# A change to a kernel

A Trainium2 kernel in raw Bass. Each change is traced through the code before it is run; then its result is given, and at the end why.

## The inputs

From the reference program:

~~~python
D_MODEL = 2048
BATCH = 1
SEQ = 1024
DEPTH = 1
D_MIX = D_MODEL
D_CONV = D_MIX // 2
CONV_GROUPS = 8
CONV_WIDTH = 31
D_SSD = D_MIX - D_CONV
SSD_HEAD_DIM = 64
SSD_HEADS = D_SSD // SSD_HEAD_DIM
SSD_GROUPS = 2
SSD_STATE = 128
SSD_CONV_WIDTH = 4
SSD_CHUNK = 128
SSD_XBC = D_SSD + 2 * SSD_GROUPS * SSD_STATE
D_IN_TOTAL = 2 * D_CONV + D_SSD + SSD_XBC + SSD_HEADS
N_EXPERTS = 32
N_EXPERT_GROUPS = 8
EXPERTS_PER_GROUP = N_EXPERTS // N_EXPERT_GROUPS
TOP_K = 2
D_EXPERT = 512
MOE_BLOCK = 128
EPS = 1e-6
kernel_name = "hymba_conformer_ssd_grouped_moe_adaln"
_drawn_inputs = setup_inputs
def setup_inputs(seed: int = 0) -> dict:
    key = jax.random.key(seed)
    ks = jax.random.split(key, 26)
    f32 = jnp.float32
    n = lambda k, s, sc: jax.random.normal(k, s, f32) * sc
    gn = SSD_GROUPS * SSD_STATE
    dt0 = jnp.exp(jax.random.uniform(ks[13], (DEPTH, SSD_HEADS), f32)
                  * (np.log(0.1) - np.log(1e-3)) + np.log(1e-3))
    return {
        "x": n(ks[0], (BATCH, SEQ, D_MODEL), 1.0),
        "c": n(ks[1], (BATCH, D_MODEL), 1.0),
        "w_mod": n(ks[2], (DEPTH, D_MODEL, 6 * D_MODEL), 0.5 * D_MODEL ** -0.5),
        "b_mod": n(ks[3], (DEPTH, 6 * D_MODEL), 0.02),
        "norm1_w": 1.0 + n(ks[4], (DEPTH, D_MODEL), 0.02),
        "w_in": n(ks[5], (DEPTH, D_MODEL, D_IN_TOTAL), D_MODEL ** -0.5),
        "conv_dw_w": n(ks[6], (DEPTH, CONV_WIDTH, D_CONV), CONV_WIDTH ** -0.5),
        "conv_dw_b": n(ks[7], (DEPTH, D_CONV), 0.02),
        "conv_ln_w": 1.0 + n(ks[8], (DEPTH, D_CONV), 0.02),
        "conv_ln_b": n(ks[9], (DEPTH, D_CONV), 0.02),
        "ssd_conv_w": n(ks[10], (DEPTH, SSD_CONV_WIDTH, SSD_XBC), SSD_CONV_WIDTH ** -0.5),
        "ssd_conv_b": n(ks[11], (DEPTH, SSD_XBC), 0.02),
        "a_log": jnp.log(jax.random.uniform(ks[12], (DEPTH, SSD_HEADS), f32, 1.0, 16.0)),
        "dt_bias": dt0 + jnp.log(-jnp.expm1(-dt0)),
        "d_skip": 1.0 + n(ks[14], (DEPTH, SSD_HEADS), 0.02),
        "ssd_norm_w": 1.0 + n(ks[15], (DEPTH, D_SSD), 0.02),
        "w_out": n(ks[16], (DEPTH, D_MIX, D_MODEL), D_MIX ** -0.5),
        "norm2_w": 1.0 + n(ks[17], (DEPTH, D_MODEL), 0.02),
        "w_router": n(ks[18], (D_MODEL, N_EXPERTS), D_MODEL ** -0.5),
        "router_bias": n(ks[19], (N_EXPERTS,), 0.01),
        "w_gate": n(ks[20], (DEPTH, N_EXPERTS, D_MODEL, D_EXPERT), D_MODEL ** -0.5),
        "w_up": n(ks[21], (DEPTH, N_EXPERTS, D_MODEL, D_EXPERT), D_MODEL ** -0.5),
        "w_down": n(ks[22], (DEPTH, N_EXPERTS, D_EXPERT, D_MODEL), D_EXPERT ** -0.5),
        "final_norm_w": 1.0 + n(ks[23], (D_MODEL,), 0.02),
    }
def setup_inputs(seed=0):
    import zlib
    import numpy as np
    out = dict(_drawn_inputs(seed))
    spreads = {}
    factors = {'norm1_w': 3.723,
     'conv_dw_b': 13.842,
     'conv_ln_w': 21.635,
     'conv_ln_b': 23.286,
     'ssd_conv_b': 10.229,
     'd_skip': 51.264,
     'ssd_norm_w': 18.681,
     'final_norm_w': 8.13,
     'norm2_w': 4.422}
    for name, (base, spread) in spreads.items():
        noise = np.random.default_rng([zlib.crc32(name.encode()), seed]).standard_normal(out[name].shape)
        drawn = base * np.exp(spread * noise) if base else spread * noise
        out[name] = __import__('jax').numpy.asarray(drawn.astype(out[name].dtype))
    for name, factor in factors.items():
        out[name] = (out[name] * factor).astype(out[name].dtype)
    return out
~~~

## The kernel

This version passes the check below. Parts that the changes do not touch are left out, as marked.

~~~python
from contextlib import ExitStack
import numpy as np
import concourse.bass as bass
from concourse import mybir
F32 = mybir.dt.float32
U32 = mybir.dt.uint32
I32 = mybir.dt.int32
F32R = mybir.dt.float32r
ALU = mybir.AluOpType
ACT = mybir.ActivationFunctionType
X = mybir.AxisListType.X
ds = bass.ds
P = 128
D = 2048
KT = D // P
SEQ = 1024
TT = SEQ // P
# ... lines 18 to 22 left out
XBC = DS + 4 * P
XT = XBC // P
# ... lines 25 to 27 left out
E = 32
G = 8
FE = 512
FT = FE // P
BLK = 64
EG = E // G
PACK, SHIFT = 4, 6
MAX_ITEMS = 2 * SEQ // BLK + E - 1
NI = MAX_ITEMS + 3
EPS = 1e-6
BIG = 1e30
V_TAP, V_CB, V_LNW, V_LNB, V_STAP, V_SB, V_SNW, V_D, NV = 0, 31, 32, 33, 34, 38, 39, 40, 41
class Order:
    def __init__(self, eng, sem, base=0):
        self.eng, self.sem, self.base, self.n = eng, sem, base, 0
# ... lines 43 to 46 left out
def hybrid_layer(nc, x, c, w_mod, b_mod, norm1_w, w_in, conv_dw_w, conv_dw_b, conv_ln_w, conv_ln_b,
# ... lines 48 to 52 left out
    def scratch(name, shape, dt=F32):
        return nc.dram_tensor(name, shape, dt, kind="Internal").ap()
    ycv_d = scratch("ycv_d", (CT, P, SEQ))
    zs_d = scratch("zs_d", (CT, P, SEQ))
    xbc_d = scratch("xbc_d", (XT, P, SEQ))
    cst_d = scratch("cst_d", (TT * H, P))
    modp_d = scratch("modp_d", (7, P, 1024))
    modr_d = scratch("modr_d", (2, D))
    modg_d = scratch("modg_d", (P, D // 2))
# ... lines 62 to 67 stand in the diff
        assert name not in sems
        sems[name] = nc.alloc_semaphore(name=name)
        return sems[name]
    def retire_semaphores():
        nc.clear_and_free_semaphores(list(sems.values()))
# ... lines 73 to 78 left out
    def bcast(v, n):
        return row_of(v).broadcast_to((P, n))
    with top:
        ps = top.enter_context(nc.psum_tensor("ps", [P, 8 * 512], F32))
        ident = sb(top, "ident", [P, P])
        ones = sb(top, "ones", [P, P])
        mean_at = nc.sbuf_base
        sb(top, "mean", [P, P])
        tri_at = nc.sbuf_base
        tri = sb(top, "tri", [P, P])
        tris = sb(top, "tris", [P, P])
        epsc = sb(top, "epsc", [P, 1])
        vecs_at = nc.sbuf_base
# ... lines 92 to 94 left out
        gw = sb(top, "gw", [P, TT, 2])
# ... lines 96 to 106 left out
        with ExitStack() as st:
# ... lines 108 to 227 left out
            def evacuate_x(eng, copy, j, done):
                for q in range(4):
                    eng.wait_ge(s_xtr, 4 * j + q + 1)
                    at = xt_bank(4 * j + q)
                    copy(hT[:, 4 * q:4 * q + 4, j * P:(j + 1) * P],
                         ps[:, at:at + 512].rearrange("p (a b) -> p a b", b=P)).then_inc(done, 1)
# ... lines 234 to 263 left out
            BANK_Y, BANK_O, BANK_X, BANK_C, BANK_T = 0, 1024, 2048, 3072, 3584
# ... lines 265 to 286 left out
            def ssd_sync(sp):
# ... lines 288 to 302 left out
                sp.wait_ge(s_xs, 16 * (XT - 1))
# ... lines 304 to 309 left out
                sp.wait_ge(s_xs, 16 * XT)
# ... lines 311 to 315 left out
                sp.wait_ge(s_cb, XT)
# ... lines 317 to 342 left out
            def pe_diag(pe, j):
# ... lines 344 to 347 left out
                for g in range(2):
                    pe.wait_ge(s_m, 2 * j + g + 1)
                    for q in range(4 * g, 4 * g + 4):
                        at = BANK_Y + q * P
# ... lines 352 to 379 left out
            def ssd_tensor(pe):
                pe.wait_ge(s_pad, XT)
# ... lines 382 to 399 left out
            def ssd_scalar(act):
# ... lines 401 to 425 left out
                def round_y(j, g):
                    act.wait_ge(s_ytr, 2 * j + g + 1)
                    act.activation(toks(0, g, j), tiles(ps[:, BANK_T:BANK_T + 512]), ACT.Copy).then_inc(s_hi, 1)
# ... lines 429 to 453 left out
            def ssd_vector(dve):
                def mask(j):
# ... lines 456 to 458 left out
                    dve.tensor_tensor(cbm[:], ps[:, BANK_C:BANK_C + 2 * P].rearrange("p (g l) -> p g l", g=2),
                                      tri[:, None, :].broadcast_to((P, 2, P)), ALU.mult).then_inc(s_cbm, 1)
                    dve.wait_ge(s_cbm, j + 1)
                    for g in range(2):
                        dve.wait_ge(s_ee, 2 * j + g + 1)
                        e = ee[:, j % 3, 8 * g:8 * g + 8, :]
                        dve.tensor_tensor(e, e, cbm[:, g:g + 1, :].broadcast_to((P, 8, P)), ALU.mult).then_inc(s_m, 1)
# ... lines 466 to 522 left out
            with nc.Block() as block:
                @block.sync
                def _(sp):
# ... lines 526 to 566 left out
                def _(pool):
                    pool.memset(vrow[:], 0.0).then_inc(s_vz, 1)
                    pool.memset(ident[:], 0.0).then_inc(s_const, 1)
                    pool.memset(ones[:], 1.0).then_inc(s_const, 1)
                    pool.memset(tri[:], 1.0).then_inc(s_const, 1)
                    pool.memset(tris[:], 1.0).then_inc(s_const, 1)
# ... lines 573 to 674 left out
                def _(pe):
# ... lines 676 to 690 left out
                    def mod_columns(part):
                        pe.wait_ge(s_mrow, part + 1)
                        for a in range(PT):
                            at = sum_bank(part) + 2 * a
                            last = pe.matmul(ps[:, at:at + 2], mrows[:, a * P:(a + 1) * P], pick[:], start=True, stop=True)
                        last.then_inc(s_mcol, 1)
                    for j in range(TT):
                        pe.wait_ge(s_xn, j + 1)
                        for q in range(4):
                            wait_xt_bank_free(pe, 4 * j + q - 6)
                            for a in range(4):
                                t = 4 * q + a
                                at = xt_bank(4 * j + q) + a * P
# ... lines 704 to 821 left out
                def _(act):
# ... lines 823 to 881 left out
                    act.activation(meanr[:], ones[:], ACT.Copy, scale=1.0 / P).then_inc(s_mr, 1)
# ... lines 883 to 905 left out
                    for i in range(1, NB):
# ... lines 907 to 938 left out
                        else:
                            act.wait_ge(s_cb, XT)
                            act.activation(xc[:, 0, xbc_tile(XT - 1), :], acc[:, 0:P], ACT.Silu).then_inc(s_x6, 1)
# ... lines 942 to 1042 left out
                def _(dve):
# ... lines 1044 to 1085 left out
                    dve.tensor_copy(vecs[:, :, 0:V_D], ps[:, 3584:3584 + XT * V_D].rearrange("p (a b) -> p a b", b=V_D)).then_inc(s_colv, 1)
# ... lines 1087 to 1152 left out
                    def cs_copies():
                        dve.wait_ge(s_cs0, 1)
                        flat = lambda a: a.rearrange("p j h -> p (j h)")
                        dve.tensor_copy(flat(dx[5]), ps[:, 3328:3456]).then_inc(s_csr, 1)
                        dve.tensor_copy(flat(dx[6]), ps[:, 3072:3200]).then_inc(s_csr, 1)
                        dve.tensor_copy(flat(dx[0]), ps[:, 3200:3328]).then_inc(s_csr, 1)
# ... lines 1159 to 1203 left out
        with ExitStack() as st:
# ... lines 1205 to 1214 left out
            assert nc.sbuf_base <= wro_at
            gslot_at = wro_at + 3 * 512 * 4
            gslot = nc.alloc_sbuf_tensor_at("gslot", [P, 2, 512], F32, offset=gslot_at)
            assert gslot_at + 2 * 512 * 4 <= 229368
            xb = nc.alloc_sbuf_tensor_at("xb", [P, TT // 2, D], F32, offset=ys_off)
            mod_in = nc.alloc_sbuf_tensor_at("mod_in", [P, 5, KT], F32, offset=mean_at)
            mod_scale = nc.alloc_sbuf_tensor_at("mod_scale", [P, 2, KT // 2], F32, offset=mean_at + 5 * KT * 4)
            mod_shift = nc.alloc_sbuf_tensor_at("mod_shift", [P, 2, KT // 2], F32, offset=mean_at + 6 * KT * 4)
            x1T = nc.alloc_sbuf_tensor_at("x1T", [P, D], F32, offset=yc_at + 12 * D)
            wr = nc.alloc_sbuf_tensor_at("wr", [P, KT, E], F32, offset=mslot_at)
            wrs = nc.alloc_sbuf_tensor_at("wrs", [P, KT, E], F32, offset=mslot_at + KT * E * 4)
            wrb = nc.alloc_sbuf_tensor_at("wrb", [P, KT, E], F32, offset=gslot_at)
            v_at = (vecs_at + 31) // 32 * 32
            sqj = nc.alloc_sbuf_tensor_at("sqj", [P, 512], mybir.dt.bfloat16, offset=v_at)
            lsb = nc.alloc_sbuf_tensor_at("lsb", [P, TT // 2, E], F32, offset=v_at + 1024)[:]
            lgt = nc.alloc_sbuf_tensor_at("lgt", [P, P], F32, offset=tri_at)
            lgl = nc.alloc_sbuf_tensor_at("lgl", [P, TT // 2, P], F32, offset=yc_at + 12 * D)
# ... lines 1232 to 1238 stand in the diff
            PIECES = 2 * HALF
            flat = lambda a: a.rearrange("p a b -> p (a b)")
            small = flat(da[:])
            ssq2, std2, rst2 = small[:, 0:TT], small[:, TT:2 * TT], small[:, 2 * TT:3 * TT]
            scol, bcol, crow = small[:, 32:32 + KT], small[:, 48:48 + KT], small[:, 64:64 + E]
            mcol = flat(dtt[:])
# ... lines 1245 to 1257 left out
            s_wor, s_wos, s_wou = sem("w_out_rounded"), sem("w_out_split"), sem("w_out_used")
# ... lines 1259 to 1271 left out
            KORD = list(range(CT, 2 * CT)) + list(range(CT))
# ... lines 1273 to 1308 left out
            def load(sp, o, m):
# ... lines 1310 to 1313 left out
                if m < 8:
                    half, t0 = k_tile(q, 0)
                    src = we_gu[kind][visit(o), half, :, t0:t0 + 4, :].rearrange("c t f -> c (t f)")
                    sp.dma_start(ring[:, s, :], src).then_inc(s_we[m], 16)
                else:
                    assert m % 2 == 0 and slot(o, m + 1) == s + 1
# ... lines 1320 to 1322 left out
            def place(name, shape, dt=F32, at=None):
                if at is None:
                    at = place_at[0]
                    place_at[0] += (int(np.prod(shape[1:])) * 4 + 31) // 32 * 32
                return nc.alloc_sbuf_tensor_at(name, shape, dt, offset=ys_off + at)
            KB = 1024
            ring = place("ring", [P, NSLOT, D], F32, 0)
# ... lines 1330 to 1339 stand in the diff
            place_at[0] = NSLOT * 8 * KB
            gix, gws, grs = place("gix", [P, NI], U32), place("gws", [P, NI]), place("grs", [P, NI])
            tix, oixc, pace = place("tix", [P, 1], U32), place("oixc", [P, 1], U32), place("pace", [P, 1])
# ... lines 1343 to 1348 stand in the diff
            pace2 = nc.alloc_sbuf_tensor_at("pace2", [P, 1], F32, offset=tri_at + 480)
            assert NI * 4 <= 384
            TEMP_END = NSLOT * 8 + 17
            g2row = place("g2row", [P, HALF_ROW], F32, TEMP_END * KB)
            xrow = place("xrow", [P, HALF_ROW], F32, (TEMP_END + 4) * KB)
            xT_at = place_at[0]
            xT = place("xT", [P, KT // 2, 2, BLK])
            orow = place("orow", [P, HALF_ROW])
            gsl, hb = place("gsl", [P, FE // 2]), place("hb", [P, FE // 2])
            hidT = place("hidT", [P, 2, 2, BLK])
            xs = place("xs", [P, HALF_ROW])
            assert place_at[0] <= TEMP_END * KB
            place_at[0] = xT_at
            def t3(name, a, b=None):
                return place(name, [P, a] if b is None else [P, a, b])
            def choice_tiles(half):
                big, group, row = [P, HT, E], [P, HT, G], [P, HT]
                names = [("sgm", big), ("sel", big), ("msk", big), ("wv", big), ("q1", group), ("q2", group), ("q3", group),
                         ("q4", group), ("gs", group), ("keep", group), ("r1", row), ("r2", row)]
                if half == 0:
                    names += [("oa", big), ("ob", big)]
# ... lines 1370 to 1393 stand in the diff
            s_its, o_p5 = sem("items_stored"), sem("p5_order")
            s_gp, s_g2 = sem("g2_partials_loaded"), sem("g2_summed")
# ... lines 1396 to 1401 stand in the diff
            s_dt = [sem(f"down_part_done{t}") for t in range(FT)]
            s_xm = sem("rows_scaled")
            s_xz, s_tix, s_oixc, s_xr2, s_xt2, s_xT = (
                sem("rows_zeroed"), sem("row_index_ready"), sem("out_index_ready"), sem("rows_loaded"),
# ... lines 1406 to 1417 left out
            BANK_ID, BANK_T = 1024, 2560
            def last_item(eng):
                return eng.value_load(nitems_d[0:1, 0:1], min_val=E - 1, max_val=MAX_ITEMS - 1)
            def item_before_last(eng):
                return eng.value_load(nitems_d[0:1, 3 + E // PACK:4 + E // PACK], min_val=E - 2, max_val=MAX_ITEMS - 2)
# ... lines 1423 to 1426 left out
            with nc.Block() as block:
# ... lines 1428 to 1436 left out
                def logits(pe, j, ts=range(KT), part=0):
                    pe.wait_ge(s_xe, group(j, ts[-1] // 4) + 1)
                    at = lcols(j, part)
# ... lines 1440 to 1443 left out
                def logit_parts(pe, j):
                    late = j >= HT
                    pe.wait_ge(s_xe, group(TT - 1, 2) + 1 if late else group(j, 3) + 1)
# ... lines 1447 to 1467 left out
                def block_end(eng, b, j):
                    if j < HT - 1:
                        eng.wait_ge(s_oa, (HT - 1) * b + j + 1)
                    else:
                        eng.wait_ge(s_wou, KT * (b + 1))
# ... lines 1473 to 1513 left out
                def _(sp):
                    for g in range(PIECES):
# ... lines 1516 to 1531 left out
                        if g == HALF + 2:
                            sp.wait_ge(s_wou, HALF)
# ... lines 1534 to 1536 left out
                    sp.wait_ge(s_wou, PIECES)
# ... lines 1538 to 1556 left out
                    sp.wait_ge(s_its, 16)
# ... lines 1558 to 1582 left out
                def _(pool):
# ... lines 1584 to 1588 left out
                    pool.wait_ge(s_wou, 3)
# ... lines 1590 to 1597 left out
                    for j in range(HT, TT):
                        pool.wait_ge(s_wou, HALF + 1 + 4 * (j - HT))
# ... lines 1600 to 1602 left out
                    for j in range(HT):
                        pool.wait_ge(s_wou, HALF + 16 + 4 * j)
                        pool.wait_ge(s_res, 12 + j + 1)
                        pool.dma_start(h2_d[j * P:(j + 1) * P, :], x1_tile(j)).then_inc(s_h2s[j], 16)
                        pool.dma_start(x1_d[j * P:(j + 1) * P, :], x1_tile(j)).then_inc(s_x1[j], 16)
                    pool.wait_ge(s_wou, HALF + 44)
                    pool.iota(i128[:], [[1, P]], base=0, channel_multiplier=0).then_inc(s_io, 1)
                    pool.iota(ip[:], [[0, 1]], base=0, channel_multiplier=1).then_inc(s_io, 1)
# ... lines 1611 to 1623 stand in the diff
                        pool.tensor_tensor(pace[:], ones[:, 0:1], ones[:, 0:1], ALU.mult)
                        pool.indirect_dma_start(out=xrow[:], out_offset=None, in_=h2_half,
                                                in_offset=bass.IndirectOffsetOnAxis(ap=tix[:], axis=0),
                                                bounds_check=x_rows, oob_is_err=False).then_inc(s_xr2, 16)
                    def scatter(i):
                        pool.wait_ge(s_or, i + 1)
                        pool.tensor_copy(oixc[:], gix[:, ds(i, 1)]).then_inc(s_oixc, 1)
                        pool.wait_ge(s_oixc, i + 1)
                        pool.tensor_tensor(pace[:], ones[:, 0:1], ones[:, 0:1], ALU.mult)
                        pool.indirect_dma_start(out=x1_half,
# ... lines 1634 to 1645 stand in the diff
                    for j in range(TT):
# ... lines 1647 to 1653 stand in the diff
                        scatter(i)
                    pool.wait_ge(s_xs, n + 2)
                    gather(n + 2, gix[:, ds(n + 2, 1)])
                    for j in range(TT):
                        pool.wait_ge(s_xf[j], 16)
# ... lines 1659 to 1664 left out
                    pool.tensor_tensor(pace2[:], ones[:, 0:1], ones[:, 0:1], ALU.mult)
                    pool.indirect_dma_start(out=prow, out_offset=None, in_=x1_d[:, :],
                                            in_offset=bass.IndirectOffsetOnAxis(ap=pix[:], axis=0),
                                            bounds_check=x_tokens, oob_is_err=False).then_inc(s_pr, 16)
# ... lines 1669 to 1671 left out
                    pool.indirect_dma_start(out=out[:, :], out_offset=bass.IndirectOffsetOnAxis(ap=pix[:], axis=0),
                                            in_=prow, in_offset=None,
                                            bounds_check=x_tokens, oob_is_err=False).then_inc(s_ps, 16)
                    pool.wait_ge(s_ps, 16)
                @block.tensor
                def _(pe):
                    for g in range(PIECES):
                        half, i, k, s = g // HALF, g % KT, KORD[g % KT], g % 3
# ... lines 1680 to 1693 left out
                        last.then_inc(s_wou, 1)
                        if g in SUMS:
# ... lines 1696 to 1701 left out
                            for q in range(2):
                                at = 2048 + 1024 * (c % 2) + 512 * q
# ... lines 1704 to 1709 left out
                        if g == HALF + 7:
                            pe.wait_ge(s_wrs, 2)
                            pe.matmul(ps[:, 3584:4096], ones[:], flat(wrb[:]), start=True, stop=True).then_inc(s_cm, 1)
# ... lines 1713 to 1723 left out
                        if g == HALF + 60:
# ... lines 1725 to 1733 left out
                    pe.wait_ge(s_of, 8 * HT)
                    for n in range(2):
                        for half in range(2):
                            c0 = HALF_ROW * half + 512 * n
                            last = pe.matmul(ps[BLK * half:BLK * half + BLK, BANK_G2 + 512 * n:BANK_G2 + 512 * n + 512],
# ... lines 1739 to 1760 stand in the diff
                    words = [packed_word(pe, 0)]
                    pe.wait_ge(s_ls, 2)
                    pe.wait_ge(s_g2, 2)
                    pe.wait_ge(s_xs, 1)
                    transpose_rows(pe, range(8))
                    begin = 0
                    for o in range(E):
                        if o % PACK == PACK - 2 and o + 2 < E:
                            words.append(packed_word(pe, o // PACK + 1))
# ... lines 1770 to 1780 left out
                def _(act):
# ... lines 1782 to 1797 left out
                    def std(half):
                        act.wait_ge(s_sq2, half + 1)
# ... lines 1800 to 1813 left out
                    def exp_logits(half):
                        act.wait_ge(s_ls, half + 1)
                        act.activation(rex[:, HT * half:HT * half + HT, :], lsum, ACT.Exp, scale=-1.0).then_inc(s_rex, 1)
                    for g in range(PIECES):
                        act.wait_ge(s_wo[g % 3], 16 * (g // 3) + 16)
                        if g >= 3:
                            act.wait_ge(s_wou, g - 2)
# ... lines 1821 to 1823 left out
                        if g == CT:
                            act.dma_start(biasr[:], row_of(router_bias).broadcast_to((P, E))).then_inc(s_bi, 16)
                        if 1 <= g <= CT:
                            round_y(g - 1)
                        for c in range(6):
# ... lines 1829 to 1834 left out
                            if c >= 2 and g == SUMS[c] + 4:
                                act.wait_ge(s_row, c + 1)
                                at = 2048 + 1024 * (c % 2)
                                act.activation(mslot[0:1, :], ps[0:1, at:at + 1024], ACT.Copy).then_inc(s_rc, 1)
# ... lines 1839 to 1847 left out
                        if g == HALF + 6:
# ... lines 1849 to 1859 left out
                        if g == HALF + 63:
                            act.wait_ge(s_ll, HT + 1)
                            act.activation(lgl[:].rearrange("p j m -> p (j m)"), ps[:, BANK_L:BANK_L + HT * P], ACT.Copy).then_inc(s_lc, 1)
                        if g - 3 in EARLIER_AT:
                            i2, b2 = EARLIER[EARLIER_AT.index(g - 3)]
# ... lines 1865 to 1870 stand in the diff
                            evacuate(HT + j - 1, 3)
                    evacuate(TT - 1, 3)
                    std(1)
                    exp_logits(1)
# ... lines 1875 to 1878 left out
                    act.wait_ge(s_tab, 1)
                    act.dma_start(nitems_d[:, :], nit[0:1, :]).then_inc(s_its, 16)
                    act.wait_ge(s_its, 16)
# ... lines 1882 to 1920 left out
                def _(dve):
# ... lines 1922 to 1959 left out
                    def columns():
                        dve.wait_ge(s_mct, 1)
                        at = lambda v: ps[:, 3072 + v * KT:3072 + (v + 1) * KT]
                        dve.tensor_copy(small[:, 96:112], at(2)).then_inc(s_col, 1)
                        dve.tensor_copy(small[:, 112:128], at(3)).then_inc(s_col, 1)
                        dve.wait_ge(s_col, 2)
                        dve.tensor_tensor(scol, at(0), small[:, 96:112], ALU.add).then_inc(s_col, 1)
                        dve.tensor_tensor(bcol, at(1), small[:, 112:128], ALU.add).then_inc(s_col, 1)
                        dve.wait_ge(s_col, 4)
                        dve.scalar_tensor_tensor(out=scol, in0=scol, scalar=1.0, in1=at(4), op0=ALU.add, op1=ALU.mult).then_inc(s_col, 1)
# ... lines 1970 to 1978 left out
                    def bias_logits(half):
                        n = 2 * half
                        dve.wait_ge(s_lg, (HT, 3 * HT)[half])
                        rst = rst2[:, HT * half:HT * half + HT][:, :, None].broadcast_to((P, HT, E))
                        at = lcols(HT * half)
# ... lines 1984 to 1987 left out
                        dve.wait_ge(s_lsa, half + 1)
                        if half == 0:
                            dve.tensor_tensor(lsum, lsum, crow[:, None, :].broadcast_to((P, HT, E)), ALU.add).then_inc(s_ls, 1)
# ... lines 1991 to 1996 left out
                        dve.tensor_tensor(lsum, lsum, crow[:, None, :].broadcast_to((P, HT, E)), ALU.add).then_inc(s_ls, 1)
                    def reduce_squares(half):
                        dve.wait_ge(s_sqp, 16 * half + 16)
                        dve.tensor_reduce(ssq2[:, HT * half:HT * half + HT], ssqp[:, HT * half:HT * half + HT, :], X,
                                          ALU.add).then_inc(s_sq2, 1)
                    def rstd(half):
                        dve.wait_ge(s_std2, half + 1)
                        dve.reciprocal(rst2[:, HT * half:HT * half + HT], std2[:, HT * half:HT * half + HT]).then_inc(s_rst2, 1)
                        dve.wait_ge(s_rst2, half + 1)
                    def expert_columns():
                        dve.wait_ge(s_mi, 80)
                        at = lambda v: mod_in[:, v, :].rearrange("c (h t) -> c h t", h=2)
                        dve.tensor_tensor(mod_scale[:], at(0), at(2), ALU.add).then_inc(s_mo, 1)
                        dve.tensor_tensor(mod_shift[:], at(1), at(3), ALU.add).then_inc(s_mo, 1)
                        dve.wait_ge(s_mo, 2)
                        dve.scalar_tensor_tensor(out=mod_scale[:], in0=mod_scale[:], scalar=1.0, in1=at(4),
                                                 op0=ALU.add, op1=ALU.mult).then_inc(s_mo, 1)
                    order = Order(dve, o_p5)
                    tt = lambda o, a, b, op: order(dve.tensor_tensor(o, a, b, op))
                    ts = lambda o, a, s1, s2, p0, p1=None: order(
# ... lines 2017 to 2029 stand in the diff
                        tt(q2, c4[0], c4[1], ALU.min)
                        tt(q3, c4[2], c4[3], ALU.max)
                        tt(q4, c4[2], c4[3], ALU.min)
                        tt(gs, q1, q3, ALU.max)
                        tt(q1, q1, q3, ALU.min)
# ... lines 2035 to 2040 stand in the diff
                        red(r1, keep, ALU.max)
                        tt(keep, keep, bc(r1, G), ALU.is_equal)
                    def masked(sel, msk, wv, keep, **_):
                        kb = keep[:, :, :, None].broadcast_to((P, HT, G, E // G))
                        by_group = lambda a: a.rearrange("p j (g c) -> p j g c", c=E // G)
                        ts(by_group(msk), kb, BIG, -BIG, ALU.mult, ALU.add)
                        tt(by_group(wv), by_group(sel), kb, ALU.mult)
                        tt(msk, msk, wv, ALU.add)
                    def take_best(k, msk, wv, oa, ob, r1, r2, **_):
                        o = oa if k == 1 else ob
                        red(r1, msk, ALU.max)
                        tt(wv, msk, bc(r1, E), ALU.is_equal)
                        tt(wv, wv, wE[:, None, :].broadcast_to((P, HT, E)), ALU.mult)
                        red(r2, wv, ALU.max)
                        tt(o, wv, bc(r2, E), ALU.is_equal)
                        if k == 1:
                            order(dve.scalar_tensor_tensor(out=msk, in0=o, scalar=-BIG, in1=msk, op0=ALU.mult, op1=ALU.add))
                    def weigh(half, sgm, wv, oa, ob, r1, **_):
                        w = gw[:, HT * half:HT * half + HT, :]
                        for k, o in enumerate((oa, ob)):
                            tt(wv, sgm, o, ALU.mult)
# ... lines 2062 to 2066 left out
                    for g in range(PIECES):
# ... lines 2068 to 2094 left out
                        if g == HALF + 4:
                            columns()
                        if g == HALF + 5:
                            reduce_squares(0)
                        if g == HALF + 6:
                            scale_router(0)
                        if g == HALF + 7:
                            rstd(0)
                            scale_router(1)
                        if g == HALF + 13:
                            logit_bias()
                        if g == HALF + 9:
# ... lines 2107 to 2168 stand in the diff
                    ROW, ITEM = range(2)
# ... lines 2170 to 2191 stand in the diff
                    dve.tensor_copy(grs[:], ps[:, BANK_T + NI:BANK_T + 2 * NI]).then_inc(s_gws, 1)
                    dve.tensor_copy(gws[:], ps[:, BANK_T:BANK_T + NI]).then_inc(s_gws, 1)
                    dve.wait_ge(s_gws, 2)
                    dve.wait_ge(s_its, 16)
                    n_items = item_before_last(dve)
                    def modulate_rows(j):
                        mods = lambda m, a: m[:, :, 4 * a:4 * a + 4].rearrange("c h t -> c t h")[:, :, :, None].broadcast_to((P, 4, 2, BLK))
# ... lines 2199 to 2240 left out
                    dve.tensor_copy(pix[0:BLK, :], tok[0:BLK, ds(n_items, 1)]).then_inc(s_pix, 1)
                    dve.tensor_copy(pix[BLK:P, :], tok[BLK:P, ds(n_items + 1, 1)]).then_inc(s_pix, 1)
# ... lines 2243 to 2276 left out
~~~

## The check

Each version is built for the chip and then run in the instruction-level simulator with its race detector on. The run must end, and the outputs must be finite and agree with the reference within bounds. A version can fail by a data race, a semaphore race, a deadlock, NaN or inf, wrong values, a read of memory that it has not written, or a refusal by the build. The simulator fills memory that was never written with NaN and refuses most reads of bytes that still belong to an earlier tile. The race detector takes semaphore waits and drains, with what follows from them, as order. Queue order serves between TensorE's matmuls and transposes, except in the row-tile case below; on another engine it does not order a compute instruction's write after an earlier compute instruction's read, whatever the distance. It also counts as data races, when nothing orders them, two engines on one PSUM bank and 32-partition quadrant, reads included; two matmuls from different row tiles of one tiling mode into one bank and quadrant; and two Pool instructions in which different Q7 cores both read or both write the same 16 partitions, the cores being counted from each operand's start partition. A wait on an engine's compute instruction covers its earlier compute instructions. Most reads of SBUF or PSUM bytes last written under another tensor's name are refused, padding included.

## Change 1, to the kernel above

~~~diff
--- before.py
+++ after.py
@@ -62,6 +62,7 @@
     x1_d = scratch("x1_d", (SEQ, D))
     h2_d = scratch("h2_d", (SEQ, D))
     nitems_d = scratch("nitems_d", (1, 4 + E // 4), I32)
+    bounds_d = scratch("bounds_d", (1, 2), I32)
     top = ExitStack()
     sems = {}
     def sem(name):
@@ -1232,7 +1233,10 @@
             fold = nc.alloc_sbuf_tensor_at("fold", [P, E], F32, offset=v_at + 1536)
             wE = nc.alloc_sbuf_tensor_at("wE", [P, E], F32, offset=v_at + 1664)
             w8 = nc.alloc_sbuf_tensor_at("w8", [P, G], F32, offset=v_at + 1792)
-            assert v_at + 1824 <= vecs_at + XT * NV * 4
+            bnd = nc.alloc_sbuf_tensor_at("bnd", [P, 2], I32, offset=v_at + 1824)
+            consts = nc.alloc_sbuf_tensor_at("consts", [P, 16], F32, offset=v_at + 1856)
+            fid, pside, pf, pw = consts[:, 0:TT], consts[:, TT:TT + 1], consts[:, TT + 1:TT + 2], consts[:, 12:12 + PACK]
+            assert v_at + 1920 <= vecs_at + XT * NV * 4
             BANK_L = 3072
             HT = TT // 2
             HALF = 4 * KT
@@ -1330,10 +1334,12 @@
             LAST_FREE = NP * (E - 1) - (NSLOT - NP)
             free_slot = [SLOT[(LAST_FREE + n) % NSLOT] for n in range(NSLOT - NP)]
             frow, prow, pjunk = ring[:, free_slot[8], :], ring[:, free_slot[9], :], ring[:, slot(E - 1, 0), :]
-            hot = place("hot", [P, 2 * TT, P], F32, 64 * KB)
+            same = place("same", [P, 2 * TT, NI], F32, 64 * KB)
+            hots = [place("hot0", [P, TT, BLK], F32, 69 * KB), place("hot1", [P, TT, BLK], F32, 93 * KB)]
             gp = place("gp", [P, D], F32, 72 * KB)
-            val = place("val", [P, 2 * TT, NI], F32, 80 * KB)
-            val2 = place("val2", [P, 2 * TT, 2, NI], F32, 85 * KB)
+            val2 = place("val2", [P, 2 * TT, 2, NI], F32, 80 * KB)
+            val = place("val", [P, 2 * TT, NI], F32, 88 * KB + 512)
+            assert 2 * TT * NI * 4 <= 4 * KB + 512
             i128 = place("i128", [P, P], I32, 94 * KB)
             ip = place("ip", [P, 1], I32, 95 * KB)
             iid = place("iid", [P, TT], I32, 95 * KB + 256)
@@ -1343,6 +1349,7 @@
             ssq3, rst3 = place("ssq3", [P, TT]), place("rst3", [P, TT])
             nit = place("nit", [P, 4 + E // 4], I32)
             tok = nc.alloc_sbuf_tensor_at("tok", [P, NI], U32, offset=tri_at)
+            f128 = nc.alloc_sbuf_tensor_at("f128", [P, P], F32, offset=tri_at)
             pix = nc.alloc_sbuf_tensor_at("pix", [P, 1], U32, offset=tri_at + 384)
             pssq = nc.alloc_sbuf_tensor_at("pssq", [P, 1], F32, offset=tri_at + 416)
             prst = nc.alloc_sbuf_tensor_at("prst", [P, 1], F32, offset=tri_at + 448)
@@ -1370,24 +1377,21 @@
                 return {n: place(f"{n}_{half}", shape)[:] for n, shape in names}
             place_at[0] = 64 * KB
             early = choice_tiles(0)
-            count = t3("count", P)
             assert place_at[0] <= 72 * KB
             place_at[0] = xT_at
             late = choice_tiles(1)
             o12 = place("o12", [P, 2, TT, E])
             late["oa"], late["ob"] = o12[:, 0, HT:TT, :], o12[:, 1, HT:TT, :]
-            ab, tp = t3("ab", TT, E), t3("tp", TT, E)
+            ab, tp = t3("ab", E, TT), t3("tp", TT, E)
+            carry, incl = t3("carry", E, TT), t3("incl", E, TT)
             wv2 = place("wv2", [P, 2, TT, E])
-            f128, fid = t3("f128", P), t3("fid", TT)
-            pf, pside = t3("pf", 1), t3("pside", 1)
-            i64, f64 = place("i64", [P, P], I32), t3("f64", P)
             cnt_i, nb_i = place("cnt_i", [P, E], I32), place("nb_i", [P, E], I32)
             nb, xinc, code, first = (t3(n, E) for n in ("nb", "xinc", "code", "first"))
             df = t3("df", 2, TT)
             ci = place("ci", [P, 2 * TT], I32)
             part_i = place("part_i", [P, 2, 2 * TT], I32)
             part = t3("part", 2, 2 * TT)
-            pw, pk4, pk = t3("pw", PACK), t3("pk4", E // 4, 4), t3("pk", E // 4)
+            pk4, pk = t3("pk4", E // 4, 4), t3("pk", E // 4)
             s_io, s_ab, s_pre, s_hot, s_ids, s_tab = (
                 sem("iotas_ready"), sem("choices_ready"), sem("prefix_done"),
                 sem("one_hots_ready"), sem("slot_ids_done"), sem("items_ready"))
@@ -1396,6 +1400,7 @@
             assert place_at[0] <= TEMP_END * KB and ys_off + (TEMP_END + 8) * KB <= 229368
             s_gb = sem("g2_bias_added")
             s_gix, s_gws = sem("row_indices_ready"), sem("row_weights_ready")
+            s_bnd, s_bds = sem("bounds_ready"), sem("bounds_stored")
             s_val, s_tbl, s_xs = sem("weight_one_hots_ready"), sem("weight_table_done"), sem("rows_normed")
             s_fr, s_xf = sem("final_w_loaded"), [sem(f"x1_reloaded{j}") for j in range(TT)]
             s_guq = [sem(f"gate_up_quarter_done{q}") for q in range(4)]
@@ -1611,13 +1616,15 @@
                     pool.iota(iid[:], [[P, TT]], base=0, channel_multiplier=1).then_inc(s_io, 1)
                     for j in range(HT, TT):
                         pool.wait_ge(s_res, 16 + 8 + j - HT + 1)
+                        pool.wait_ge(s_wou, HALF + 50 + j - HT)
                         pool.dma_start(h2_d[j * P:(j + 1) * P, 0:1536], x1_tile(j)[:, 0:1536]).then_inc(s_h2s[j], 16)
+                    for j in range(HT, TT):
+                        pool.wait_ge(s_wou, HALF + 54 + j - HT)
                         pool.dma_start(x1_d[j * P:(j + 1) * P, 0:1536], x1_tile(j)[:, 0:1536]).then_inc(s_x1[j], 16)
                     for j in range(HT, TT):
                         pool.wait_ge(s_res, 16 + 12 + j - HT + 1)
                         pool.dma_start(h2_d[j * P:(j + 1) * P, 1536:D], x1_tile(j)[:, 1536:D]).then_inc(s_h2s[j], 16)
                     pool.memset(xrow[:], 0.0).then_inc(s_xz, 1)
-                    pool.wait_ge(s_its, 16)
                     def gather(i, col):
                         pool.tensor_copy(tix[:], col).then_inc(s_tix, 1)
                         pool.wait_ge(s_tix, i + 1)
@@ -1634,12 +1641,15 @@
                                                 out_offset=bass.IndirectOffsetOnAxis(ap=oixc[:], axis=0),
                                                 in_=orow[:], in_offset=None,
                                                 bounds_check=x_rows, oob_is_err=False, compute_op=ALU.add).then_inc(s_os, 16)
-                    x_rows = pool.value_load(nitems_d[0:1, 1:2], min_val=0, max_val=2 * SEQ - 1)
+                    pool.wait_ge(s_bds, 16)
+                    x_rows = pool.value_load(bounds_d[0:1, 0:1], min_val=0, max_val=2 * SEQ - 1)
+                    x_tokens = pool.value_load(bounds_d[0:1, 1:2], min_val=0, max_val=SEQ - 1)
                     pool.wait_ge(s_xz, 1)
                     for j in range(TT):
                         pool.wait_ge(s_h2s[j], 16 if j < HT else 32)
                     pool.wait_ge(s_gix, 1)
                     gather(0, gix[:, 0:1])
+                    pool.wait_ge(s_its, 16)
                     n = item_before_last(pool)
                     pool.wait_ge(s_xs, 1)
                     gather(1, gix[:, 1:2])
@@ -1647,7 +1657,6 @@
                         pool.wait_ge(s_x1[j], 16)
                     for j in range(HT):
                         pool.wait_ge(s_x1b[j], 16)
-                    x_tokens = pool.value_load(nitems_d[0:1, 2 + E // PACK:3 + E // PACK], min_val=0, max_val=SEQ - 1)
                     with pool.Fori(0, n) as i:
                         pool.wait_ge(s_xs, i + 2)
                         gather(i + 2, gix[:, ds(i + 2, 1)])
@@ -1739,22 +1748,21 @@
                                              ones[:, 0:BLK], gp[:, c0:c0 + 512], start=True, stop=True)
                     last.then_inc(s_g2, 1)
                     pe.wait_ge(s_ab, 1)
-                    for j in range(TT):
-                        last = pe.matmul(ps[:, 512:512 + E], ones[:], ab[:, j, :], start=(j == 0), stop=(j == TT - 1))
-                    last.then_inc(s_pre, 1)
-                    rhs = ab[:].rearrange("p a b -> p (a b)")
-                    pe.matmul(ps[:, 0:TT * E], tris[:], rhs, start=True, stop=False)
-                    for j in range(1, TT):
-                        last = pe.matmul(ps[:, E * j:TT * E], ones[:], rhs[:, 0:(TT - j) * E], start=False, stop=(j == TT - 1))
-                    last.then_inc(s_pre, 1)
+                    rhs = ab[:].rearrange("p e j -> p (e j)")
+                    pe.matmul(ps[:, 512:512 + TT * E], ones[:], rhs, start=True, stop=True).then_inc(s_pre, 1)
+                    pe.matmul(ps[:, 0:TT * E], tris[:], rhs, start=True, stop=True).then_inc(s_pre, 1)
                     for a in range(2 * TT):
-                        pe.wait_ge(s_hot, a + 1)
-                        last = pe.matmul(ps[:, BANK_ID:BANK_ID + NI], hot[:, a, :], val[:, a, :], start=(a == 0), stop=(a == 2 * TT - 1))
+                        if a % TT == 0:
+                            pe.wait_ge(s_hot, a // TT + 1)
+                        for c in (0, BLK):
+                            last = pe.matmul(ps[c:c + BLK, BANK_ID:BANK_ID + NI], hots[a // TT][:, a % TT, :], val[:, a, :],
+                                             start=(a == 0), stop=(a == 2 * TT - 1))
                     last.then_inc(s_ids, 1)
                     pe.wait_ge(s_val, 1)
                     for a in range(2 * TT):
-                        last = pe.matmul(ps[:, BANK_T:BANK_T + 2 * NI], hot[:, a, :], val2[:, a, :, :].rearrange("p v n -> p (v n)"),
-                                         start=(a == 0), stop=(a == 2 * TT - 1))
+                        for c in (0, BLK):
+                            last = pe.matmul(ps[c:c + BLK, BANK_T:BANK_T + 2 * NI], hots[a // TT][:, a % TT, :],
+                                             val2[:, a, :, :].rearrange("p v n -> p (v n)"), start=(a == 0), stop=(a == 2 * TT - 1))
                     last.then_inc(s_tbl, 1)
                     pe.wait_ge(s_its, 16)
                     n_items = last_item(pe)
@@ -1865,6 +1873,9 @@
                             evacuate(HT + i2, b2)
                         if g == HALF + 44:
                             exp_logits(0)
+                        if g == HALF + 48:
+                            act.wait_ge(s_bnd, 2)
+                            act.dma_start(bounds_d[:, :], bnd[0:1, :]).then_inc(s_bds, 16)
                     for j in range(HT):
                         squares(7, (j,))
                         if j > 0:
@@ -2017,13 +2028,14 @@
                         dve.tensor_scalar(o, a, s1, s2, p0, p1) if p1 is not None else dve.tensor_scalar(o, a, s1, s2, p0))
                     red = lambda o, a, op: order(dve.tensor_reduce(o, a, X, op))
                     bc = lambda a, n: a[:, :, None].broadcast_to((P, HT, n))
-                    def best_group(half, sgm, sel, q1, q2, q3, q4, gs, keep, r1, **_):
+                    def scores(half, sgm, sel, **_):
                         if half == 0:
                             dve.wait_ge(s_bi, 16)
                         dve.wait_ge(s_rex, half + 1)
                         ts(sgm, rex[:, HT * half:HT * half + HT, :], 1.0, None, ALU.add)
                         order(dve.reciprocal(sgm, sgm))
                         tt(sel, sgm, biasr[:, None, :].broadcast_to((P, HT, E)), ALU.add)
+                    def group_scores(sel, q1, q2, q3, q4, gs, **_):
                         v = sel.rearrange("p j (g c) -> p j g c", c=E // G)
                         c4 = [v[:, :, :, n] for n in range(4)]
                         tt(q1, c4[0], c4[1], ALU.max)
@@ -2035,6 +2047,7 @@
                         tt(q2, q2, q4, ALU.max)
                         tt(q1, q1, q2, ALU.max)
                         tt(gs, gs, q1, ALU.add)
+                    def best_group(gs, keep, r1, **_):
                         red(r1, gs, ALU.max)
                         tt(keep, gs, bc(r1, G), ALU.is_equal)
                         tt(keep, keep, w8[:, None, :].broadcast_to((P, HT, G)), ALU.mult)
@@ -2107,62 +2120,71 @@
                             expert_columns()
                         if g == HALF + 42:
                             bias_logits(0)
+                        if g == HALF + 44:
+                            dve.memset(bnd[:, 0:1], 2 * SEQ - 1).then_inc(s_bnd, 1)
+                            dve.memset(bnd[:, 1:2], SEQ - 1).then_inc(s_bnd, 1)
+                            for a in range(PACK):
+                                order(dve.memset(pw[:, a:a + 1], float(1 << SHIFT * a)))
                         if g == HALF + 45:
                             dve.wait_ge(s_io, 3)
-                            order(dve.tensor_copy(count[:], i128[:]))
-                            ts(wE[:], count[:, 0:E], -1.0, float(E), ALU.mult, ALU.add)
-                            ts(w8[:], count[:, 0:G], -1.0, float(G), ALU.mult, ALU.add)
+                            order(dve.tensor_copy(f128[:], i128[:]))
+                            ts(wE[:], f128[:, 0:E], -1.0, float(E), ALU.mult, ALU.add)
+                            ts(w8[:], f128[:, 0:G], -1.0, float(G), ALU.mult, ALU.add)
                         if g == HALF + 46:
-                            best_group(0, **early)
-                        if g == HALF + 48:
+                            order(dve.tensor_copy(fid, iid[:]))
+                            ts(fid, fid, -1.0, float(SEQ), ALU.mult, ALU.add)
+                            order(dve.tensor_copy(pf, ip[:]))
+                            ts(pside, pf, float(BLK) - 0.5, 2.0 * SEQ, ALU.is_gt, ALU.add)
+                        if g == HALF + 47:
+                            scores(0, **early)
+                        if g == HALF + 50:
+                            group_scores(**early)
+                        if g == HALF + 51:
+                            best_group(**early)
+                        if g == HALF + 52:
                             masked(**early)
+                        if g == HALF + 53:
                             take_best(1, **early)
-                        if g == HALF + 50:
+                        if g == HALF + 55:
                             take_best(2, **early)
-                        if g == HALF + 52:
+                        if g == HALF + 57:
                             weigh(0, **early)
                     residual(7, True)
                     residual(7, False)
                     dve.wait_ge(s_res, 8 * HT)
-                    order(dve.memset(nit[:, 1:2], 2 * SEQ - 1))
-                    order(dve.memset(nit[:, 2 + E // PACK:3 + E // PACK], SEQ - 1))
-                    for a in range(PACK):
-                        order(dve.memset(pw[:, a:a + 1], float(1 << SHIFT * a)))
-                    order(dve.tensor_copy(f128[:], i128[:]))
-                    order(dve.tensor_copy(fid[:], iid[:]))
-                    ts(fid[:], fid[:], -1.0, float(SEQ), ALU.mult, ALU.add)
-                    order(dve.tensor_copy(pf[:], ip[:]))
-                    ts(i64[:], i128[:], BLK - 1, None, ALU.bitwise_and)
-                    order(dve.tensor_copy(f64[:], i64[:]))
-                    ts(pside[:], pf[:], float(BLK) - 0.5, 2.0 * SEQ, ALU.is_gt, ALU.add)
                     order(dve.tensor_copy(o12[:, 0, 0:HT, :], early["oa"]))
                     order(dve.tensor_copy(o12[:, 1, 0:HT, :], early["ob"]))
+                    order(dve.memset(carry[:], 1.0))
+                    order(dve.memset(carry[:, :, 0:1], 0.0))
                     reduce_squares(1)
                     rstd(1)
                     bias_logits(1)
-                    best_group(1, **late)
+                    scores(1, **late)
+                    group_scores(**late)
+                    best_group(**late)
                     masked(**late)
                     take_best(1, **late)
                     take_best(2, **late)
-                    dve.tensor_tensor(ab[:], o12[:, 0, :, :], o12[:, 1, :, :], ALU.add).then_inc(s_ab, 1)
+                    by_tile = lambda a: a.rearrange("p e j -> p j e")
+                    dve.tensor_tensor(by_tile(ab[:]), o12[:, 0, :, :], o12[:, 1, :, :], ALU.add).then_inc(s_ab, 1)
                     weigh(1, **late)
                     visits = lambda a: a.rearrange("p (g c) -> p c g", c=EG)
                     runs = lambda a: a.rearrange("p (c g) -> p c g", c=EG)
+                    flat = lambda a: a[:].rearrange("p e j -> p (e j)")
                     dve.wait_ge(s_pre, 1)
-                    ts(cnt_i[:], ps[:, 512:512 + E], float(BLK - 1), float(BLK), ALU.add, ALU.max)
+                    order(dve.tensor_tensor_scan(out=flat(incl), data0=flat(carry), data1=ps[:, 512:512 + TT * E], initial=0.0,
+                                                 op0=ALU.mult, op1=ALU.add))
+                    ts(cnt_i[:], incl[:, :, TT - 1], float(BLK - 1), float(BLK), ALU.add, ALU.max)
                     ts(nb_i[:], cnt_i[:], 6, None, ALU.logical_shift_right)
                     order(dve.tensor_copy(runs(nb[:]), visits(nb_i[:])))
                     order(dve.tensor_tensor_scan(out=xinc[:], data0=ones[:, 0:E], data1=nb[:], initial=0.0,
                                                  op0=ALU.mult, op1=ALU.add))
                     tt(first[:], xinc[:], nb[:], ALU.subtract)
                     ts(visits(code[:]), runs(first[:]), float(BLK), None, ALU.mult)
-                    ts(nit[:, 0:1], xinc[:, E - 1:E], -1.0, None, ALU.add)
-                    ts(nit[:, 3 + E // PACK:4 + E // PACK], xinc[:, E - 1:E], -2.0, None, ALU.add)
-                    tt(pk4[:], xinc[:].rearrange("p (w a) -> p w a", a=PACK), pw[:, None, :].broadcast_to((P, E // PACK, PACK)), ALU.mult)
-                    red(pk[:], pk4[:], ALU.add)
-                    dve.tensor_copy(nit[:, 2:2 + E // PACK], pk[:]).then_inc(s_tab, 1)
                     dve.wait_ge(s_pre, 2)
-                    tt(tp[:], ps[:, 0:TT * E].rearrange("p (j e) -> p j e", e=E), code[:, None, :].broadcast_to((P, TT, E)), ALU.add)
+                    tt(tp[:], by_tile(ps[:, 0:TT * E].rearrange("p (e j) -> p e j", j=TT)),
+                       code[:, None, :].broadcast_to((P, TT, E)), ALU.add)
+                    tt(tp[:, 1:TT, :], tp[:, 1:TT, :], by_tile(incl[:, :, 0:TT - 1]), ALU.add)
                     tt(wv2[:], tp[:, None, :, :].broadcast_to((P, 2, TT, E)), o12[:], ALU.mult)
                     red(df[:], wv2[:], ALU.add)
                     order(dve.tensor_copy(ci[:], df[:].rearrange("p k j -> p (k j)")))
@@ -2170,22 +2192,25 @@
                     ts(part_i[:, ROW, :], ci[:], BLK - 1, None, ALU.bitwise_and)
                     ts(part_i[:, ITEM, :], ci[:], 6, None, ALU.logical_shift_right)
                     order(dve.tensor_copy(part[:], part_i[:]))
+                    along = lambda a, n: a[:, :, None].broadcast_to((P, TT, n))
                     for k in range(2):
-                        for j in range(TT):
-                            a = TT * k + j
-                            dve.tensor_scalar(hot[:, a, :], f64[:], part[:, ROW, a:a + 1], None, ALU.is_equal)
-                            dve.tensor_scalar(val[:, a, :], f128[:, 0:NI], part[:, ITEM, a:a + 1], fid[:, j:j + 1],
-                                              ALU.is_equal, ALU.mult).then_inc(s_hot, 1)
+                        at = slice(TT * k, TT * k + TT)
+                        tt(same[:, at, :], f128[:, None, 0:NI].broadcast_to((P, TT, NI)), along(part[:, ITEM, at], NI), ALU.is_equal)
+                        tt(val[:, at, :], same[:, at, :], along(fid, NI), ALU.mult)
+                        dve.tensor_tensor(hots[k][:], f128[:, None, 0:BLK].broadcast_to((P, TT, BLK)), along(part[:, ROW, at], BLK),
+                                          ALU.is_equal).then_inc(s_hot, 1)
+                    ts(nit[:, 0:1], xinc[:, E - 1:E], -1.0, None, ALU.add)
+                    ts(nit[:, 3 + E // PACK:4 + E // PACK], xinc[:, E - 1:E], -2.0, None, ALU.add)
+                    tt(pk4[:], xinc[:].rearrange("p (w a) -> p w a", a=PACK), pw[:, None, :].broadcast_to((P, E // PACK, PACK)), ALU.mult)
+                    red(pk[:], pk4[:], ALU.add)
+                    dve.tensor_copy(nit[:, 2:2 + E // PACK], pk[:]).then_inc(s_tab, 1)
                     dve.wait_ge(s_ids, 1)
                     vid = ps[:, BANK_ID:BANK_ID + NI]
-                    dve.tensor_scalar(gix[:], vid, -2.0, pside[:], ALU.mult, ALU.add).then_inc(s_gix, 1)
+                    dve.tensor_scalar(gix[:], vid, -2.0, pside, ALU.mult, ALU.add).then_inc(s_gix, 1)
                     for k in range(2):
-                        for j in range(TT):
-                            a = TT * k + j
-                            dve.tensor_scalar(val2[:, a, 0, :], f128[:, 0:NI], part[:, ITEM, a:a + 1], gw[:, j, k:k + 1],
-                                              ALU.is_equal, ALU.mult)
-                            last = dve.tensor_scalar(val2[:, a, 1, :], f128[:, 0:NI], part[:, ITEM, a:a + 1], rst2[:, j:j + 1],
-                                                     ALU.is_equal, ALU.mult)
+                        at = slice(TT * k, TT * k + TT)
+                        dve.tensor_tensor(val2[:, at, 0, :], same[:, at, :], along(gw[:, :, k], NI), ALU.mult)
+                        last = dve.tensor_tensor(val2[:, at, 1, :], same[:, at, :], along(rst2[:, 0:TT], NI), ALU.mult)
                     last.then_inc(s_val, 1)
                     dve.tensor_scalar(tok[:], vid, -1.0, float(SEQ), ALU.mult, ALU.add).then_inc(s_tok, 1)
                     dve.wait_ge(s_tbl, 1)
~~~

### Trace

**Step 1. The hunks in order.**
- DRAM `bounds_d` (1, 2) I32.
- SBUF `bnd` at `v_at + 1824`, `consts` at `v_at + 1856` (`fid`, `pside`, `pf`, `pw`).
- `same` at 64 KB, `hot0` 69 KB, `hot1` 93 KB, `val2` 80 KB, `val` 88.5 KB.
- `f128` at `tri_at`, beside `lgt`, `tok`, `pix`.
- `count`, `i64`, `f64` removed; `ab` becomes [P, E, TT]; `carry`, `incl` added.
- Semaphores `s_bnd`, `s_bds`.
- Pool: `s_wou` waits on the stores; the `s_its` wait moves behind `gather(0)`; bounds come from `bounds_d`.
- PE: single matmuls into `ps[:, 512:768]` and `ps[:, 0:256]`; id and table matmuls split into column halves.
- ACT: DMA of `bnd` at `g == HALF + 48`.
- DVE: `best_group` split; constants moved into the `g` loop; a scan builds `incl`; one-hots batched; `nit` writes move later.

**Step 2. Numbers.** TT = 8, HT = 4, HALF = 64, PIECES = 128, E = 32, XT = (1024 + 512)/128 = 12, MAX_ITEMS = 32 + 31 = 63, NI = 66.

**Step 3. Do `bnd` and `consts` fit?** `consts` is 64 bytes and ends at `v_at + 1920`. The limit is `vecs_at + 12*41*4 = vecs_at + 1968`, and `v_at` adds at most 31: 1951 ≤ 1968. `w8` ends at 1824, `bnd` takes 1824..1832. Columns: `fid` 0:8, `pside` 8, `pf` 9, `pw` 12:16, all disjoint.

**Step 4. Do the ring-area tiles overlap?** In bytes: `same` is 16·66·4 = 4224, 65536..69760. `hot0` is 8·64·4 = 2048, 70656..72704. `gp` takes 73728..81920. `val2` is 8448, 81920..90368. `val` takes 90624..94848. `hot1` takes 95232..97280. `i128` at 94 KB takes 96256..96768, inside `hot1`; `ip` starts at 97280, just past it. The last reader of `i128` is `order(dve.tensor_copy(f128[:], i128[:]))` at `HALF + 45`, and the later copies into `i64` and `f128` are removed. The write of `hots[1]` follows many `order` steps and semaphore waits. The body of `Order` is left out; a wait on a later DVE instruction covers the earlier read. `same` and `hot0` overwrite `early`, whose last readers are the two ordered copies into `o12`, far earlier in the same chain. The temporaries lose `f128`, `i64`, `f64` (1536 bytes) plus small ones and gain 2048 bytes; the full list of later placements is not formed here.

**Step 5. Who else owns the bytes of `f128`?** `f128` spans `tri_at..tri_at + 512`. `lgt = alloc_sbuf_tensor_at("lgt", [P, P], F32, offset=tri_at)` covers exactly the same 512 bytes. Before the change `f128` lay in the temporaries. It is now written once, at g = 109, and read at g = 109 (`wE`, `w8`) and again after the loop: `f128[:, None, 0:NI]` and `f128[:, None, 0:BLK]`. A write of `lgt` between these would make the late read a refused one; a use of `lgt` that nothing orders against the write at g = 109 would be a race.

No printed line reads or writes `lgt`; its uses are left out. What is printed: `bias_logits(0)` runs at `HALF + 42`, before the `f128` write, behind `dve.wait_ge(s_lg, HT)`. The second half has its own buffer: `act.wait_ge(s_ll, HT + 1)` then a copy of `HT * P` columns into `lgl` at `HALF + 63`, waiting on a count past the first HT. `logit_parts` also branches on `late = j >= HT`. So the only printed late staging goes to `lgl`, not to `tri_at`. No failure follows from printed lines; the risk stays open.

`tok` overwrites bytes 0..264 after `dve.wait_ge(s_ids, 1)`. PE raises `s_ids` after `pe.wait_ge(s_hot, 2)`, and the second `s_hot` increment sits on the last reader of `f128`. That orders it. `val2` now reads `same`, not `f128`. `pix` at +384 and `pace2` at +480 are written later, behind `s_tbl` and `s_pix`-stage lines.

**Step 6. The bounds path.** DVE memsets 2047 and 1023 at g = 108, `s_bnd` reaches 2. ACT waits for 2 at g = 112 and starts the DMA of `bnd[0:1, :]`, both words written. Pool waits `s_bds >= 16` before both `value_load`s. Can ACT's wait close a cycle? DVE at g = 108 needs nothing printed from ACT beyond 112: `scores(0)` at 111 waits `s_rex >= 1`, raised at ACT's g = 108. `s_io >= 3` needs Pool past `s_wou >= 108`. Pool's earlier stores need `s_wou` up to 64 + 16 + 12 = 92. No cycle appears.

**Step 7. Pool's new waits and the moved one.** `s_wou` targets are 114..117 and 118..121, below 128. `gather(0)` no longer waits on `s_its`; it needs `x_rows` (`s_bds`), `xrow` (`s_xz`), `h2_d` (`s_h2s`) and `gix` (`s_gix`), all waited for. `item_before_last(pool)` reads `nitems_d` directly after the moved `pool.wait_ge(s_its, 16)`.

**Step 8. Are unwritten words of `nit` read?** The memsets of columns 1 and 10 are gone; columns 0, 2..9 and 11 are written. `act.dma_start(nitems_d[:, :], nit[0:1, :])` copies all 12. The two columns carry NaN fill or earlier bytes. Printed loads take columns 0 and 11; the loads of columns 1 and 10 moved to `bounds_d`. `nit` lies at `NSLOT * 8 KB` plus a small offset, below `xT_at`. Whether an earlier tile owns those bytes under another name depends on `ys_off` and `NSLOT`, which are left out. If it does, the copy reads 8 foreign bytes and is refused. The region starts at `ys_off` and `xb` alone takes its first 32 KB, with `g2row` 17 KB above the ring end, so earlier ownership is plausible. The check states that most such reads are refused, padding included. Nothing printed writes these columns under the name `nit`.

Either case is a read of bytes this kernel never wrote as `nit`: never written, or written under another name. The check lists "a read of memory that it has not written" as a failure. The DMA runs on every schedule, after `act.wait_ge(s_tab, 1)`.

**Step 9. Prefix arithmetic.** Bank 1 holds per-(e, j) counts. The scan computes state·carry + count, with carry 0 at j = 0, so `incl[e, j]` is the inclusive sum per expert. `incl[:, :, 7]` is the total. `tp[j]` = within-tile prefix + `code` + `incl[e, j-1]`, equal to the old sum. DVE reads bank 1 after `s_pre >= 1` while PE writes bank 0; different banks. The scan has one PSUM input. The `carry` memsets are ordered.

**Step 10. The split matmuls.** At a = 0 both halves use `start=True`, on partitions 0..63 and 64..127. The Trainium skill, PSUM — Partial Sum Buffer, states that the clear covers only the quadrants written, and that column tiles may share a bank. The groups stay independent. Both halves equal the old `hot` with `f64 = i & 63`. `s_hot` is waited at 1 (a = 0) and 2 (a = 8), and its increment covers the earlier `val` write. Widths 66 and 132 fit banks 2 and 5.

**Step 11. Weighing.** Space, semaphores and arithmetic close. The `f128`/`lgt` overlap is possible but unshown. The firmest finding is step 8: the removed memsets leave `nit[0, 1]` and `nit[0, 10]` unwritten while the unchanged DMA reads the whole row. The forecast is a refused read at that DMA.

Verdict before the run: it reads memory that it has not written, or goes out of bounds (chance of passing: 35 in 100).

### Result

The version read memory that it had not written, or went out of bounds.

~~~text
RuntimeError: Attempt to read data for sbuf tensor nit_6146 (id: 127) accessed memory that's potentially conflicting with
  - wol (line 77, 
~~~

## Trying a fix

Step 8 found this fault: `nit_6146` is the row the DMA into `nitems_d` reads, and `wol` is the earlier owner of columns 1 and 10. Line 77 belongs to `wol`, where the message is cut. Both columns need a write under `nit` before `s_tab`.

~~~diff
--- before.py
+++ after.py
@@ -2202,4 +2202,6 @@
                     ts(nit[:, 0:1], xinc[:, E - 1:E], -1.0, None, ALU.add)
                     ts(nit[:, 3 + E // PACK:4 + E // PACK], xinc[:, E - 1:E], -2.0, None, ALU.add)
+                    order(dve.memset(nit[:, 1:2], 0))
+                    order(dve.memset(nit[:, 2 + E // PACK:3 + E // PACK], 0))
                     tt(pk4[:], xinc[:].rearrange("p (w a) -> p w a", a=PACK), pw[:, None, :].broadcast_to((P, E // PACK, PACK)), ALU.mult)
                     red(pk[:], pk4[:], ALU.add)
~~~

All twelve columns of `nit` are then written by the time `s_tab` is raised, so the DMA meets no bytes of `wol`. The values are unused, since both bounds come from `bounds_d`. The memsets add no tile or semaphore and stand beside writes of the same row. What remains is a fault behind this stop, in the item loop or in Pool's earlier first gather; that risk is moderate. Chance of passing: 77 in 100.

The patched version passed the check.

The run confirms that writing columns 1 and 10 under `nit` before `s_tab` removes the refused read; the patched version was not run on a chip. The patch ends the refused read by two small ordered writes and gives up no part of the change. No printed load takes the two columns, so as far as the printed lines show the kernel computes the same values with and without the writes, and the patch only quiets the check. The message does not say which columns were `wol`'s, and that no load uses the two zeros is likely only, since `packed_word` is left out.

## Why change 1 failed

The rule comes from the check: most reads of SBUF or PSUM bytes last written under another tensor's name are refused, padding included. A DMA that copies a whole row reads every word of it, used or not.

Before the change, `order(dve.memset(nit[:, 1:2], 2 * SEQ - 1))` and the memset of `nit[:, 2 + E // PACK:3 + E // PACK]` completed the row of 12 words. Without them, 8 of its 48 bytes had no write as `nit`.

On a chip the DMA would copy two stale words into `nitems_d`; both bounds now load from `bounds_d`, and the printed loads take columns 0 and 11, so likely only the checker objects (not run; `packed_word` is left out).

The trace in hindsight. The forecast was right. Step 8 decided it, and its finding holds: it counted columns 1 and 10 as unwritten against the full-row DMA. One clause of step 4 is false: of the two tiles only `same` overwrites `early`. By the printed `choice_tiles(0)`, `early` takes 3904 bytes, 65536..69440, and `hot0` starts at 70656; the slip does not touch the verdict. Step 8 rested partly on left-out values (`ys_off`, `NSLOT`) for earlier ownership; the message settles that doubt by naming `wol`, where the step had offered `xb` as a hint. Step 5 rested on the unprinted uses of `lgt`, and step 4 on the unprinted body of `Order` and an unformed space sum. The patched version keeps the `f128`/`lgt` overlap, the `hot1`/`i128` overlap and those placements, so the check accepts them.

To carry over. When a change removes writes to some columns of a tile, list the columns still written and compare them with every instruction or DMA that reads the tile, the unchanged ones included. Words that a DMA copies count as read even when no later load uses the copy.
